# Opening norm statistics, PE warm-up matmuls, and earlier prefetch of output-projection weights and residual tiles

A Trainium2 kernel in Tile, reviewed for correctness before it was run.

## The reference

~~~python
import math
import jax, jax.numpy as jnp
from jax import lax
import numpy as np
D_MODEL = 1024
BATCH = 1
SEQ = 1024
DEPTH = 2
N_A_LAYERS = DEPTH // 2
N_B_LAYERS = DEPTH - N_A_LAYERS
GLA_HEADS = 4
GLA_DK = D_MODEL // 2
GLA_DV = D_MODEL
GLA_HK = GLA_DK // GLA_HEADS
GLA_HV = GLA_DV // GLA_HEADS
GLA_GATE_RANK = 16
GLA_GATE_NORM = 16.0
GLA_CHUNK = 64
DIFF_HEADS = 8
DIFF_HD = D_MODEL // (2 * DIFF_HEADS)
DIFF_VD = 2 * DIFF_HD
DIFF_QK = DIFF_HEADS * 2 * DIFF_HD
DIFF_V = DIFF_HEADS * DIFF_VD
Q_BLOCK = 128
ROPE_THETA = 10000.0
D_FF = 2816
CONV_WIDTH = 3
EPS = 1e-6
kernel_name = 'yoco_gla_diffattn_convffn'
def rmsnorm(x, w):
    xf = x.astype(jnp.float32)
    y = xf * lax.rsqrt(jnp.mean(xf * xf, axis=-1, keepdims=True) + EPS)
    return (y * w.astype(jnp.float32)).astype(x.dtype)
def rope_tables(seq):
    pos = jnp.arange(seq, dtype=jnp.float32)
    inv = ROPE_THETA ** (-jnp.arange(0, DIFF_HD, 2, dtype=jnp.float32) / DIFF_HD)
    f = pos[:, None] * inv[None, :]
    emb = jnp.concatenate([f, f], axis=-1)
    return jnp.cos(emb), jnp.sin(emb)
def apply_rope(x, cos, sin):
    c = cos[None, :, None, None, :]
    s = sin[None, :, None, None, :]
    x1, x2 = jnp.split(x, 2, axis=-1)
    rot = jnp.concatenate([-x2, x1], axis=-1)
    return (x.astype(jnp.float32) * c + rot.astype(jnp.float32) * s).astype(x.dtype)
def gla_mix(h, w_qkvg, w_gk1, w_gk2, b_gk, onorm_w, w_o):
    B, S, _ = h.shape
    C = GLA_CHUNK
    N = S // C
    proj = h @ w_qkvg
    q, k, v, g = jnp.split(proj, [GLA_DK, 2 * GLA_DK, 2 * GLA_DK + GLA_DV], axis=-1)
    gk = jax.nn.log_sigmoid(((h @ w_gk1) @ w_gk2 + b_gk).astype(jnp.float32)) / GLA_GATE_NORM
    def heads_k(t):
        return t.astype(jnp.float32).reshape(B, N, C, GLA_HEADS, GLA_HK).transpose(0, 3, 1, 2, 4)
    q = heads_k(q) * (GLA_HK ** -0.5)
    k = heads_k(k)
    gk = heads_k(gk)
    v = v.astype(jnp.float32).reshape(B, N, C, GLA_HEADS, GLA_HV).transpose(0, 3, 1, 2, 4)
    b = jnp.cumsum(gk, axis=3)
    b_last = b[:, :, :, -1:, :]
    q_in = q * jnp.exp(b)
    k_in = k * jnp.exp(-b)
    k_end = k * jnp.exp(b_last - b)
    causal = jnp.tril(jnp.ones((C, C), dtype=bool))
    scores = jnp.einsum('bhncd,bhnjd->bhncj', q_in, k_in)
    scores = jnp.where(causal, scores, 0.0)
    o_intra = jnp.einsum('bhncj,bhnje->bhnce', scores, v)
    contrib = jnp.einsum('bhncd,bhnce->bhnde', k_end, v)
    decay = jnp.exp(b_last[:, :, :, 0, :])
    def step(state, inp):
        d, c = inp
        return d[..., None] * state + c, state
    init = jnp.zeros((B, GLA_HEADS, GLA_HK, GLA_HV), jnp.float32)
    _, s_prev = lax.scan(step, init, (jnp.moveaxis(decay, 2, 0), jnp.moveaxis(contrib, 2, 0)))
    s_prev = jnp.moveaxis(s_prev, 0, 2)
    o_inter = jnp.einsum('bhncd,bhnde->bhnce', q_in, s_prev)
    o = (o_intra + o_inter).transpose(0, 2, 3, 1, 4).reshape(B, S, GLA_HEADS, GLA_HV)
    o = rmsnorm(o.astype(h.dtype), onorm_w).reshape(B, S, GLA_DV)
    o = o * jax.nn.silu(g)
    return o @ w_o
def shared_kv(h, kv_norm_w, w_kv, cos, sin):
    B, S, _ = h.shape
    kv = rmsnorm(h, kv_norm_w) @ w_kv
    k, v = jnp.split(kv, [DIFF_QK], axis=-1)
    k = apply_rope(k.reshape(B, S, DIFF_HEADS, 2, DIFF_HD), cos, sin)
    v = v.reshape(B, S, DIFF_HEADS, DIFF_VD)
    return k, v
def diff_attn(h, k_sh, v_sh, w_q, lam_p, subln_w, w_o, lam_init, cos, sin):
    B, S, _ = h.shape
    q = apply_rope((h @ w_q).reshape(B, S, DIFF_HEADS, 2, DIFF_HD), cos, sin)
    lp = lam_p.astype(jnp.float32)
    lam = jnp.exp(jnp.sum(lp[0] * lp[1])) - jnp.exp(jnp.sum(lp[2] * lp[3])) + lam_init
    nqb = S // Q_BLOCK
    qb = jnp.moveaxis(q.reshape(B, nqb, Q_BLOCK, DIFF_HEADS, 2, DIFF_HD), 1, 0)
    kpos = jnp.arange(S)
    scale = DIFF_HD ** -0.5
    def block(args):
        qblk, i = args
        s = jnp.einsum('bqhcd,bkhcd->bhcqk', qblk, k_sh).astype(jnp.float32) * scale
        qpos = i * Q_BLOCK + jnp.arange(Q_BLOCK)
        mask = kpos[None, :] <= qpos[:, None]
        s = jnp.where(mask[None, None, None], s, -jnp.inf)
        p = jax.nn.softmax(s, axis=-1)
        a = p[:, :, 0] - lam * p[:, :, 1]
        return jnp.einsum('bhqk,bkhe->bqhe', a.astype(v_sh.dtype), v_sh)
    o = lax.map(block, (qb, jnp.arange(nqb)))
    o = jnp.moveaxis(o, 0, 1).reshape(B, S, DIFF_HEADS, DIFF_VD)
    o = rmsnorm(o, subln_w) * (1.0 - lam_init)
    return o.reshape(B, S, DIFF_V) @ w_o
def conv_ffn(h, w_in, conv_w, conv_b, w_out):
    S = h.shape[1]
    u = h @ w_in
    up = jnp.pad(u, ((0, 0), (CONV_WIDTH - 1, 0), (0, 0)))
    c = sum(up[:, j:j + S, :] * conv_w[j] for j in range(CONV_WIDTH)) + conv_b
    a, g = jnp.split(c, 2, axis=-1)
    return (jax.nn.silu(g) * a) @ w_out
def setup_inputs(seed: int = 0) -> dict:
    key = jax.random.key(seed)
    ks = jax.random.split(key, 24)
    def nrm(k, shape, scale):
        return jax.random.normal(k, shape, jnp.float32) * scale
    def gain(k, shape):
        return 1.0 + 0.02 * jax.random.normal(k, shape, jnp.float32)
    D = D_MODEL
    return {
        'x': nrm(ks[0], (BATCH, SEQ, D), 1.0),
        'attn_norm_w': gain(ks[1], (DEPTH, D)),
        'ffn_norm_w': gain(ks[2], (DEPTH, D)),
        'gla_w_qkvg': nrm(ks[3], (N_A_LAYERS, D, 2 * GLA_DK + 2 * GLA_DV), D ** -0.5),
        'gla_w_gk1': nrm(ks[4], (N_A_LAYERS, D, GLA_GATE_RANK), D ** -0.5),
        'gla_w_gk2': nrm(ks[5], (N_A_LAYERS, GLA_GATE_RANK, GLA_DK), GLA_GATE_RANK ** -0.5),
        'gla_b_gk': nrm(ks[6], (N_A_LAYERS, GLA_DK), 0.1),
        'gla_onorm_w': gain(ks[7], (N_A_LAYERS, GLA_HV)),
        'gla_w_o': nrm(ks[8], (N_A_LAYERS, GLA_DV, D), GLA_DV ** -0.5),
        'kv_norm_w': gain(ks[9], (D,)),
        'w_kv': nrm(ks[10], (D, DIFF_QK + DIFF_V), D ** -0.5),
        'diff_w_q': nrm(ks[11], (N_B_LAYERS, D, DIFF_QK), D ** -0.5),
        'diff_lambda': nrm(ks[12], (N_B_LAYERS, 4, DIFF_HD), 0.1),
        'diff_subln_w': gain(ks[13], (N_B_LAYERS, DIFF_VD)),
        'diff_w_o': nrm(ks[14], (N_B_LAYERS, DIFF_V, D), DIFF_V ** -0.5),
        'ffn_w_in': nrm(ks[15], (DEPTH, D, 2 * D_FF), D ** -0.5),
        'ffn_conv_w': nrm(ks[16], (DEPTH, CONV_WIDTH, 2 * D_FF), CONV_WIDTH ** -0.5),
        'ffn_conv_b': nrm(ks[17], (DEPTH, 2 * D_FF), 0.02),
        'ffn_w_out': nrm(ks[18], (DEPTH, D_FF, D), D_FF ** -0.5),
        'final_norm_w': gain(ks[19], (D,)),
    }
def reference(x, attn_norm_w, ffn_norm_w, gla_w_qkvg, gla_w_gk1, gla_w_gk2, gla_b_gk, gla_onorm_w, gla_w_o,
              kv_norm_w, w_kv, diff_w_q, diff_lambda, diff_subln_w, diff_w_o,
              ffn_w_in, ffn_conv_w, ffn_conv_b, ffn_w_out, final_norm_w):
    S = x.shape[1]
    cos, sin = rope_tables(S)
    h = x
    k_sh = None
    v_sh = None
    for l in range(DEPTH):
        if l == N_A_LAYERS:
            k_sh, v_sh = shared_kv(h, kv_norm_w, w_kv, cos, sin)
        a_in = rmsnorm(h, attn_norm_w[l])
        if l < N_A_LAYERS:
            h = h + gla_mix(a_in, gla_w_qkvg[l], gla_w_gk1[l], gla_w_gk2[l], gla_b_gk[l], gla_onorm_w[l], gla_w_o[l])
        else:
            j = l - N_A_LAYERS
            lam_init = 0.8 - 0.6 * math.exp(-0.3 * l)
            h = h + diff_attn(a_in, k_sh, v_sh, diff_w_q[j], diff_lambda[j], diff_subln_w[j], diff_w_o[j], lam_init, cos, sin)
        h = h + conv_ffn(rmsnorm(h, ffn_norm_w[l]), ffn_w_in[l], ffn_conv_w[l], ffn_conv_b[l], ffn_w_out[l])
    return rmsnorm(h, final_norm_w)
_drawn_inputs = setup_inputs
def setup_inputs(seed=0):
    import zlib
    import numpy as np
    out = dict(_drawn_inputs(seed))
    spreads = {}
    factors = {'ffn_norm_w': 2.716,
     'gla_onorm_w': 3.798,
     'kv_norm_w': 3.954,
     'diff_subln_w': 5.78,
     'final_norm_w': 2.83}
    for name, (base, spread) in spreads.items():
        noise = np.random.default_rng([zlib.crc32(name.encode()), seed]).standard_normal(out[name].shape)
        drawn = base * np.exp(spread * noise) if base else spread * noise
        out[name] = __import__('jax').numpy.asarray(drawn.astype(out[name].dtype))
    for name, factor in factors.items():
        out[name] = (out[name] * factor).astype(out[name].dtype)
    return out
~~~

## The kernel before

This version passed the check below.

Parts that the change does not touch are left out, as marked.

~~~python
import math
from collections import deque
from contextlib import ExitStack
import concourse.bass as bass
import concourse.tile as tile
from concourse import mybir
from concourse._compat import with_exitstack
F32 = mybir.dt.float32
F32R = mybir.dt.float32r
BF16 = mybir.dt.bfloat16
AF = mybir.ActivationFunctionType
ALU = mybir.AluOpType
AX = mybir.AxisListType
P = 128
S = 1024
D = 1024
ND = D // P
NB = S // P
HALF = 512
EPS = 1e-6
GH, GK, GV, GR = 4, 128, 256, 16
AH, HD, VD = 8, 64, 128
HR = HD // 2
DFF = 2816
NF = DFF // P
NSLOT = 44
DORD = (0, 4, 1, 5, 2, 6, 3, 7)
T256 = 7
WIN = 4
LASTF = 4
EX = 2
SK = 1
PF = (4, 4)
WHEN = {1: "22", 2: "t1", 4: "t2", 6: "t3", 8: "t4"}
CV = (2, 3, 4, 5)
VGP = 4
OGP = 4
LAM_INIT = 0.8 - 0.6 * math.exp(-0.3 * 1)
NEG = -3.0e38
G_ATTN0, G_FFN0, G_FFN1, G_KV, G_ATTN1, G_FINAL = range(6)
@with_exitstack
def trunk(
    ctx: ExitStack,
    tc: tile.TileContext,
    xT: bass.AP,
    gains: bass.AP,
    gk1: bass.AP,
    gk2: bass.AP,
    bgk: bass.AP,
    onorm: bass.AP,
    w_gla: bass.AP,
    w_go: bass.AP,
    w_in: bass.AP,
    conv: bass.AP,
    w_out: bass.AP,
    w_v: bass.AP,
    w_k: bass.AP,
    w_q: bass.AP,
    lam_p: bass.AP,
    subln: bass.AP,
    w_do: bass.AP,
    cos_t: bass.AP,
    sin_t: bass.AP,
    ident_t: bass.AP,
    maskb_t: bass.AP,
    out: bass.AP,
):
    nc = tc.nc
    PE, ACT, DVE, POOL = nc.tensor, nc.scalar, nc.vector, nc.gpsimd
    const = ctx.enter_context(tc.tile_pool(name="const", bufs=1))
    up = ctx.enter_context(tc.tile_pool(name="up", bufs=NSLOT))
    sm = ctx.enter_context(tc.tile_pool(name="sm", bufs=3))
    banks = ctx.enter_context(ExitStack())
    pp = banks.enter_context(tc.tile_pool(name="pp", bufs=8, space=bass.MemoryType.PSUM))
    dram = ctx.enter_context(tc.tile_pool(name="dram", bufs=1, space=bass.MemoryType.DRAM))
# ... lines 76 to 79 left out
    def U(name, dt=F32):
        return up.tile([P, 1026], dt, tag="u", name=uid(name))[:, 0:1024]
    def rawtile(name):
        return up.tile([P, 1024], F32, tag="raw", name=uid(name), bufs=4)
    def PS(name):
        return pp.tile([P, 512], F32, tag="p", name=uid(name))
    def PS2(name):
        return pp.tile([P, 1024], F32, tag="p2", name=uid(name), bufs=2)
    def pool_of_banks(name, n):
        nonlocal pp
        banks.close()
        pp = banks.enter_context(tc.tile_pool(name=name, bufs=n, space=bass.MemoryType.PSUM, reuse_waits="tile"))
# ... lines 92 to 101 left out
    gains_sb = const.tile([P, 6, ND], F32, name="gains_sb")
    nc.sync.dma_start(gains_sb, gains.rearrange("p (g d) -> p g d", g=6))
    ones = const.tile([P, P], F32, name="ones")
    POOL.memset(ones, 1.0)
    nhalf = const.tile([P, NB], F32, name="nhalf")
    POOL.memset(nhalf, -0.5)
# ... lines 108 to 110 left out
    for c in range(1):
        plan.append((gk1, None))
    for hd in range(GH):
        for j in range(6):
            plan.append((w_gla[hd * 6 + j], None))
    for d in range(ND):
        plan.append((w_go[DORD[d]], None))
    def plan_ffn(l):
        plan.append((*(w_in[l, q * NF + i] for i in range(2) for q in range(2)), "pair"))
# ... lines 120 to 135 left out
    LOADS, AHEAD, WENG = 3, 2, DVE
# ... lines 137 to 144 left out
    def emit_split(eng=None):
# ... lines 146 to 152 left out
        if g == "pair":
            pair.append(pieces(*raws) if len(raws) == 2 else pieces_by_form(raws[0:2], raws[2:4]))
            emit_piece()
            return
# ... lines 157 to 197 left out
    def pieces_by_form(*raws):
        held[0] = True
        xs = [sums(*r) for r in raws]
        for q in (0, 1):
# ... lines 202 to 211 left out
    def emit_piece():
        ready.append(next(pair[0]))
    def prefetch(n, eng=None):
        while len(ready) < n and (pair or loaded or nxt[0] < len(plan)):
            emit_split(eng)
        while nxt[0] < len(plan) and (not loaded and not held[0] if plan[nxt[0]][-1] == "pair" else
                                      len(loaded) + len(ready) < max(n, LOADS)):
            emit_load()
    def take():
        prefetch(1)
        r = ready.popleft()
        prefetch(AHEAD)
        return r
    def proj_half(w, X, hf, ps=None, ks=range(ND)):
        wh, wl = (t.rearrange("p (k n) -> p k n", k=ND) for t in w)
        o = PS("pf") if ps is None else ps
        for k in ks:
            xh, xl = X[k]
# ... lines 230 to 237 left out
    def rsqrt_begin(ssq_ps, n, width, eps=None):
        m = sm.tile([P, NB], F32, tag="rs_m", name=uid("rs_m"))[:, 0:width]
        y0 = sm.tile([P, NB], F32, tag="rs_y", name=uid("rs_y"))[:, 0:width]
        if eps is None:
            DVE.tensor_scalar(out=m, in0=ssq_ps, scalar1=1.0 / n, scalar2=EPS, op0=ALU.mult, op1=ALU.add)
        else:
            stt(DVE, m, ssq_ps, 1.0 / n, eps, ALU.mult, ALU.add)
        tt(POOL, y0, m, nhalf[:, 0:width], ALU.pow)
        return m, y0
    def rsqrt_end(y, width, m, y0):
        t = sm.tile([P, NB], F32, tag="rs_t", name=uid("rs_t"))[:, 0:width]
        tt(DVE, t, m, y0, ALU.mult)
        tt(DVE, t, t, y0, ALU.mult)
        DVE.tensor_scalar(out=t, in0=t, scalar1=-0.5, scalar2=1.5, op0=ALU.mult, op1=ALU.add)
        tt(DVE, y, y0, t, ALU.mult)
    def bcast_rows(col8, sl):
        ps = PS("rb")
        for i, b in enumerate(range(sl.start // P, sl.stop // P)):
            PE.matmul(ps[:, i * P:(i + 1) * P], col8[:, b:b + 1].broadcast_to([P, P]), ident, start=True, stop=True)
        return ps
    def fine(eng, o, a, b, op):
        for c in range(0, 1024, 256 if eng is POOL else 1024):
            q = slice(c, c + 256 if eng is POOL else 1024)
            tt(eng, o[:, q], a[:, q], b[:, q], op)
    def split(x, scale=1.0, eng=DVE):
        xh = U("xh", F32R)
        xl = U("xl", F32R)
        ACT.activation(xh, x, AF.Copy, scale=scale)
        if eng is POOL:
            fine(POOL, xl, x, xh.bitcast(F32), ALU.subtract)
        else:
            lo_of(DVE, xl, x, xh, scale)
        return xh, xl
    class Norm:
        pool_adds = ND - 1
        def __init__(self, g=None, want_split=True):
            self.X, self.n, self.g, self.want = [], 0, g, want_split
        def add(self, x):
            d = self.n
            self.n += 1
            if self.want:
                self.X.append(split(x, scale=1.0 if self.g is None else gain(self.g, d)))
            if d == 0:
                self.acc = U("ssq")
                tt(POOL, self.acc, x, x, ALU.mult)
            else:
                sq = U("sq")
                ACT.activation(sq, x, AF.Square)
                tt(POOL if d < self.pool_adds else DVE, self.acc, self.acc, sq, ALU.add)
        def finish1(self):
            st = PS("st")
            for b in range(NB):
                PE.matmul(st[:, b:b + 1], self.acc[:, b * P:(b + 1) * P], ones[:, 0:1], start=True, stop=True)
            self.rtok = sm.tile([P, NB], F32, tag="rtok", name=uid("rtok"), bufs=2)
            rsqrt_small(self.rtok, st[:, 0:NB], D, NB)
        def finish2(self):
            self.rbc = U("rbc")
            for hf in range(2):
                DVE.tensor_copy(self.rbc[:, H(hf)], bcast_rows(self.rtok, H(hf)))
    class Wide:
        def __init__(self, g, hs):
            self.g, self.hs, self.x = g, hs, {}
            self.acc = U("ssq")
            self.rtok = sm.tile([P, NB], F32, tag="rtok", name=uid("rtok"), bufs=2)
            self.f = {q: [] for q in ("11", "21", "22", "t1", "t2", "t3", "t4")}
        def add(self, d, hf, x):
            self.x[d] = x
            a, b = self.acc[:, H(hf)], x[:, H(hf)]
            nc.sync.dma_start(self.hs[d][:, H(hf)], b)
            if d == DORD[0]:
                ACT.activation(a, b, AF.Square)
            else:
                sq = U("sq")[:, 0:HALF]
                ACT.activation(sq, b, AF.Square)
                tt(DVE, a, a, sq, ALU.add)
        def begin(self, hf):
            st = PS("st")
            for b in range(4 * hf, 4 * hf + 4):
                PE.matmul(st[:, b:b + 1], self.acc[:, b * P:(b + 1) * P], ones[:, 0:1], start=True, stop=True)
            self.rs = rsqrt_begin(st[:, 4 * hf:4 * hf + 4], D, 4)
        def end(self, hf):
            rsqrt_end(self.rtok[:, 4 * hf:4 * hf + 4], 4, *self.rs)
# ... lines 320 to 341 left out
    class Late:
        def __init__(self, g, hs):
            self.g, self.hs, self.X, self.begun, self.ps = g, hs, [None] * ND, set(), {}
            self.acc = U("ssq")
            self.rtok = sm.tile([P, NB], F32, tag="rtok", name=uid("rtok"), bufs=2)
            self.rbc = U("rbc")
        def add(self, d, sl, x):
            if sl == H(0) and self.hs is not None:
                nc.sync.dma_start(self.hs[d], x)
            a, x = self.acc[:, sl], x[:, sl]
            if sl not in (H(0), H(1)) or sl.start in self.begun:
                sq = U("sq")[:, 0:sl.stop - sl.start]
                ACT.activation(sq, x, AF.Square)
                tt(DVE, a, a, sq, ALU.add)
            else:
                self.begun.add(sl.start)
                ACT.activation(a, x, AF.Square)
            if self.X[d] is None:
                self.X[d] = (U("xh", F32R), U("xl", F32R)) if self.g is None else U("hg")
# ... lines 361 to 369 left out
        def begin(self, sl):
            st = PS("st")
            b0, b1 = sl.start // P, sl.stop // P
            for b in range(b0, b1):
                PE.matmul(st[:, b:b + 1], self.acc[:, b * P:(b + 1) * P], ones[:, 0:1], start=True, stop=True)
            self.rs = rsqrt_begin(st[:, b0:b1], D, b1 - b0)
        def end(self, sl):
            b0, b1 = sl.start // P, sl.stop // P
            rsqrt_end(self.rtok[:, b0:b1], b1 - b0, *self.rs)
        def spread(self, sl):
            ps = bcast_rows(self.rtok, sl)[:, 0:sl.stop - sl.start]
            if self.g is None:
                DVE.tensor_copy(self.rbc[:, sl], ps)
                return
            ACT.activation(self.rbc[:, sl], ps, AF.Copy)
            for q in range(0, sl.stop - sl.start, 256):
                self.ps[sl.start + q] = ps[:, q:q + 256]
        def finish2(self, sl):
            self.spread(sl)
            if self.g is not None:
                for q in range(sl.start, sl.stop, 256):
                    self.write(slice(q, q + 256), range(ND), (2, 5))
        def write(self, sl, ds, pool):
            for d in ds:
                if d % 2 == 0:
                    self.o = U("ho")[:, 0:512].rearrange("p (d t) -> p d t", d=2)
                o = self.o[:, d % 2]
                if d in pool:
                    tt(POOL, o, self.X[d][:, sl], self.rbc[:, sl], ALU.mult)
                else:
                    tt(DVE, o, self.X[d][:, sl], self.ps[sl.start], ALU.mult)
                if d % 2 == 1:
                    nc.sync.dma_start(out.rearrange("d p t -> p d t")[:, d - 1:d + 1, sl], self.o)
    hs = [[dram.tile([P, S], F32, name=f"hs{l}_{d}") for d in range(ND)] for l in range(2)]
    td = [[dram.tile([P, 7, 2, HALF], F32, name=f"td{l}_{j}") for j in range((NF // 2 + 1) // 2)] for l in range(2)]
    nm = Norm(G_ATTN0)
    X = nm.X
    tps, qps = [PS("pf"), PS("pf")], [PS("pf"), PS("pf")]
    AHEAD, LOADS = 0, 0
    for d in range(ND):
        t = U("x")
        nc.sync.dma_start(t, xT[d])
        nm.add(t)
        if d == 0:
            ws = take()
        for hf in range(2):
            if d == 0:
                proj_half(ws, X, hf, tps[hf], [d])
                continue
            for j, x in enumerate(X[d]):
                PE.matmul(tps[hf], wg[:, d], x[:, H(hf)], start=False, stop=(d == ND - 1 and j == 1))
        if d == 0:
            wg, wgl = (t.rearrange("p (k n) -> p k n", k=ND) for t in ws)
            DVE.tensor_copy(wg[:, 1:, 96:96 + GR], wgl[:, 1:, 0:GR].bitcast(F32))
            wq = take()
        for hf in range(2):
            proj_half(wq, X, hf, qps[hf], [d])
        if d == 5:
            LOADS = 3
            prefetch(0)
    AHEAD = 2
    prefetch(1)
    del ws, wg, wgl
    ident = const.tile([P, P], F32, name="ident")
    nc.sync.dma_start(ident, ident_t)
    g2raw = U("g2raw")[:, 0:512]
    nc.sync.dma_start(g2raw, gk2)
    g2h = U("g2h", F32R)[:, 0:512]
    ACT.activation(g2h, g2raw, AF.Copy)
    lo_of(DVE, g2h[64:96], g2raw[64:96], g2h[64:96])
    bgk_sb = const.tile([P, GH], F32, name="bgk_sb")
    nc.sync.dma_start(bgk_sb, bgk)
    on_bc = U("on_bc")[:, 0:GV]
# ... lines 443 to 447 left out
    class Decay:
        def __init__(self, hd):
            self.hd = hd
        def gate(self):
# ... lines 452 to 454 left out
            for hf in range(2):
                gp = PS("gp")
                PE.matmul(gp, g2h[:, self.hd * P:(self.hd + 1) * P], T[:, H(hf)], start=True, stop=True)
                ACT.activation(ab[:, H(hf)], gp, AF.Abs, bias=bias)
                DVE.tensor_scalar(out=self.mn[:, H(hf)], in0=gp, scalar1=bias, scalar2=0.0, op0=ALU.add, op1=ALU.min)
            ACT.activation(ab, ab, AF.Exp, scale=-1.0)
            ACT.activation(ab, ab, AF.Ln, bias=1.0)
            tt(POOL, self.mn, self.mn, ab, ALU.subtract)
        def scan(self):
            b = self.b = U("b")
            for n in range(NB):
                tk = slice(n * P, (n + 1) * P)
                DVE.tensor_tensor_scan(out=b[:, tk], data0=ones, data1=self.mn[:, tk], initial=0.0,
                                       op0=ALU.mult, op1=ALU.add)
            self.dm = U("dm")
            tt(POOL, blocks(self.dm), blocks(b), blocks(b)[:, :, 63:64].broadcast_to([P, NB, P]), ALU.subtract)
        def exps(self):
# ... lines 472 to 475 left out
            self.dec = sm.tile([P, NB], F32, tag="dec", name=uid("dec"), bufs=2)
            DVE.tensor_copy(self.dec, blocks(self.b)[:, :, P - 1])
    class Head:
# ... lines 479 to 496 left out
        def k(self, hf):
# ... lines 498 to 500 left out
            else:
                prefetch(VGP)
            self.kps.append(proj_half(self.w, X, hf))
        def k_out(self):
            self.km = U("kr")
            for hf in range(2):
                tt(DVE, self.km[:, H(hf)], self.kps[hf], nm.rbc[:, H(hf)], ALU.mult)
            del self.kps, self.qps, self.w
        def decayed(self, dk):
            self.dec = dk.dec
# ... lines 511 to 517 left out
        def vg(self, n):
            if n == 0:
                self.ws = [take() for _ in range(4)]
            ps = PS("vg")
            tk = slice(n * P, (n + 1) * P)
            for k in range(ND):
                xh, xl = X[k]
                wh = self.ws[k // 2][0][:, H(k % 2)]
                wl = self.ws[k // 2][1][:, H(k % 2)]
                PE.matmul(ps, xh[:, tk], wh, start=(k == 0), stop=False)
                PE.matmul(ps, xh[:, tk], wl, start=False, stop=False)
                PE.matmul(ps, xl[:, tk], wh, start=False, stop=(k == ND - 1))
            if n == NB - 1:
                del self.ws
            c = slice((n % 4) * GV, (n % 4 + 1) * GV)
            rt = nm.rtok[:, n:n + 1]
# ... lines 534 to 536 left out
            sg = sm.tile([P, GV], F32, tag="t256", name=uid("sg"), bufs=T256)
# ... lines 538 to 542 left out
        def scores(self, n):
            tk = slice(n * P, (n + 1) * P)
            wk = PS("wk")
            PE.matmul(wk[:, 0:P], self.km[:, tk], self.qm[:, tk], start=True, stop=True)
            if n < NB - 1:
                PE.transpose(wk[:, P:2 * P], self.ke[:, tk], ident)
            sc = sm.tile([P, P], F32, tag="t128", name=uid("sc"), bufs=5)
# ... lines 550 to 553 left out
            if n < NB - 1:
                ket = sm.tile([P, P], F32, tag="t128", name=uid("ket"), bufs=5)
                DVE.tensor_copy(ket, wk[:, P:2 * P])
            self.a[n] = sc, ket, wk
        def outputs(self, n):
# ... lines 559 to 562 left out
            if n < NB - 1:
                PE.matmul(wk[:, 2 * P:4 * P], ket, v, start=True, stop=True)
            if i % 2 == 0:
                self.o = PS("op")
            o = self.o[:, (i % 2) * GV:(i % 2 + 1) * GV]
            PE.matmul(o, sc, v, start=True, stop=(n == 0))
            if n > 0:
                PE.matmul(o, self.qi[:, tk], self.st, start=False, stop=True)
            if n < NB - 1:
                s = sm.tile([P, GV], F32, tag="t256", name=uid("state"), bufs=T256)
# ... lines 573 to 577 left out
            if i == 0:
                self.ssq[j] = sm.tile([P, NB], F32, tag="ossq", name=uid("ossq"), bufs=2)
            junk = sm.tile([P, GV], F32, tag="t256", name=uid("junk"), bufs=T256)
            ACT.activation(junk, o, AF.Square, accum_out=self.ssq[j][:, i:i + 1])
            w = self.W[j][:, i * GV:(i + 1) * GV]
            tt(DVE, w, o, w, ALU.mult)
        def norm(self, j):
            ro = sm.tile([P, NB], F32, tag="ro", name=uid("ro"), bufs=2)
# ... lines 586 to 589 left out
        def turn(self, j):
            og = self.og[j] = U("og")
            for e in range(2):
                tp = PS("tp")
                for i in range(4):
                    PE.transpose(tp[:, i * P:(i + 1) * P], self.W[j][:, i * GV + e * P:i * GV + (e + 1) * P], ident)
                DVE.tensor_copy(og[:, H(e)], tp)
    od = [dram.tile([P, 2, S], F32, name=f"od{i}") for i in range(GH - 1)]
    def spill(hd, head, j):
        if hd < GH - 1:
            nc.sync.dma_start(od[hd][:, :, H(j)], head.og.pop(j).rearrange("p (e t) -> p e t", e=2))
    decs = [Decay(hd) for hd in range(GH)]
    hds = [None] * GH
    def begin(hd):
        hds[hd] = Head(hd)
    side = {}
    def after(hd, u, f, *a):
        side.setdefault(12 * hd + u, []).append((f, a))
    def gate_rank():
# ... lines 609 to 611 left out
        ACT.activation(T, tf, AF.Copy)
        lo_of(DVE, T[32:64], tf[32:64], T[32:64])
    T = U("T", F32R)
    after(0, 1, nm.finish1)
    after(0, 3, nm.finish2)
    after(0, 3, gate_rank)
    for f, u in ((lambda: hds[0].q_out(), 3), (lambda: hds[0].k_out(), 3), (decs[0].gate, 4), (decs[0].scan, 5),
                 (decs[0].exps, 6), (lambda: hds[0].decayed(decs[0]), 6)):
        after(0, u, f)
    for hd in range(GH):
        lag = 3 if hd == 0 else 0
        def call(name, *a, hd=hd):
            getattr(hds[hd], name)(*a)
        if hd > 0:
            after(hd, 1, call, "q_out")
            after(hd, 3, call, "k_out")
            after(hd, 3, lambda hd=hd: hds[hd].decayed(decs[hd]))
        for n in range(NB):
            after(hd, 5 + n + lag, call, "scores", n)
            after(hd, 6 + n + lag, call, "outputs", n)
        for j in range(2):
            after(hd, 9 + 4 * j + lag, call, "norm", j)
            after(hd, 11 + 4 * j + lag, call, "turn", j)
            after(hd, 11 + 4 * j + lag, lambda hd=hd, j=j: spill(hd, hds[hd], j))
        if hd < GH - 1:
            after(hd, 8, decs[hd + 1].gate)
            after(hd, 10, decs[hd + 1].scan)
            after(hd, 11, decs[hd + 1].exps)
    O = []
    def og_load(k):
        t = rawtile("ogr")
        nc.sync.dma_start(t, od[k // 2][:, k % 2])
        O.append(split(t))
    for k in range(OGP):
        after(GH - 1, 12 - OGP + k, og_load, k)
    def run_side(u):
        for f, a in side.pop(u, ()):
            f(*a)
    for hd in range(GH):
        begin(hd)
        for u in range(12):
            if u < 2:
                hds[hd].q(u)
            elif u < 4:
                hds[hd].k(u - 2)
            else:
                hds[hd].vg(u - 4)
            run_side(12 * hd + u)
    del X
    nf = Wide(G_FFN0, hs[0])
    wos = [take() for _ in range(4)]
    pss = [PS("wo") for _ in range(4)]
    for k in range(ND - 2):
        for d in range(4):
            proj_half(wos[d], O, 0, pss[d], [k])
        run_side(12 * GH + k)
        if k + OGP < ND - 2:
            og_load(k + OGP)
    prev = hds[GH - 1]
    for e in range(2):
        oh, ol = U("oh", F32R), U("ol", F32R)
        for j in range(2):
            src = prev.og[j][:, H(e)]
            ACT.activation(oh[:, H(j)], src, AF.Copy)
            lo_of(DVE, ol[:, H(j)], src, oh[:, H(j)])
        O.append((oh, ol))
    hx = []
    for hf in range(2):
        for d in range(ND):
            if hf == 0:
                hx.append(U("h"))
                nc.sync.dma_start(hx[d], xT[DORD[d]])
                if d >= 4:
                    wos.append(take())
            elif d == ND - 1:
                prefetch(PF[0])
            t = hx[d]
            ps = proj_half(wos[d], O, hf, *((pss[d], range(ND - 2, ND)) if hf == 0 and d < 4 else ()))
            tt(DVE, t[:, H(hf)], ps, t[:, H(hf)], ALU.add)
            nf.add(DORD[d], hf, t)
            if hf == 1:
                wos[d] = None
                if d == 1:
                    nf.begin(0)
                elif d == 2:
                    nf.end(0)
                elif 3 <= d < 7:
                    nf.factor0(d - 3)
                    nf.factor0(d + 1)
    del O, wos, pss, t, hx
    cv = const.tile([P, 2, 2 * NF, 4], F32, name="cv")
    nc.sync.dma_start(cv, conv.rearrange("p (l f c) -> p l f c", l=2, c=4))
    def ffn(l, nm, g):
        nonlocal AHEAD
        nonlocal LOADS
        F = nm.f
        FS = ("11", "t2", "21", "t3", "t1", "t4", "22")
        up_tiles = {}
        def mid(i, n, o):
            ua, ug = up_tiles[i]
            a1, a2, g1, g2 = (t[:, 2 + q * HALF:2 + (q + 1) * HALF] for t in (ua, ug) for q in range(2))
            if i < 2:
                if n == 0:
                    ACT.activation(g1, o, AF.Copy)
                elif n == 2:
# ... lines 717 to 746 left out
        def product(i, n):
            if n == 0:
                ut = [up.tile([P, 1026], F32, tag="u", name=uid("u")) for _ in range(2)]
# ... lines 750 to 752 left out
            w = take()
            o = PS("pf")
            fs = F[FS[n]]
            for k in range(ND // 2):
# ... lines 757 to 786 left out
        def spill_m():
            for dst, src in spills:
                nc.sync.dma_start(dst, src.rearrange("p (n t) -> p n t", n=2) if len(dst.shape) == 3 else src)
            spills.clear()
        def mix(i):
# ... lines 792 to 803 left out
        NJ = NF // 2
        CG = (2, 4, 6, 7, 10)
        SRC = (0, 1, 5, 4, 3, 6, 2)
        E, O, lp, rp, rraw, acc, ht = {}, {}, {}, {}, {}, {}, []
        t1, t2, t3 = {}, {}, {}
        def load_w(f):
            t = (O if f % 2 else E)[f // 2] = U("wo")
            nc.sync.dma_start(t, w_out[l, f])
        def load_r(n, j):
            if (n, j) != (0, NJ - 1):
                r = rraw[n, j] = rawtile("tr")
                k = min(2, NJ - j)
                nc.sync.dma_start(r[:, 0:k * HALF].rearrange("p (e t) -> p e t", e=k), td[l][j // 2][:, SRC[n], 0:k])
        def factors(n, j):
# ... lines 818 to 820 left out
            elif n == 1:
                x = U("ws")[:, H(0)]
                tt(DVE, x, a[0], a[1], ALU.subtract)
            elif n == 2:
# ... lines 825 to 829 left out
            elif n == 4:
                x = a[0]
                tt(DVE, x, b[0], x, ALU.subtract)
                del E[j]
            elif n == 5:
                x = b[1]
            else:
                x = b[0]
                del O[j]
            lp[n, j] = halves(x, "lp")
            rp[n, j] = halves(rraw[n, j - j % 2][:, H(j % 2)], "rp")
            if j % 2 == 1 or j == NJ - 1:
                del rraw[n, j - j % 2]
        def unit(n, j, d, sl=H(0)):
            if (n, d) not in acc:
                acc[n, d] = PS("out")
            o, w, x = acc[n, d][:, sl], lp[n, j], rp[n, j]
            xh, xl = x[:, sl], x[:, HALF + sl.start:HALF + sl.stop]
            wh, wl = w[:, d * P:(d + 1) * P], w[:, HALF + d * P:HALF + (d + 1) * P]
# ... lines 849 to 852 left out
        def shared(d, part):
# ... lines 854 to 863 left out
            if d % 2 == 1:
                del t1[d // 2], t2[d // 2], t3[d // 2]
        def gather(n, d, sl=H(0)):
            o = acc.pop((n, d))
            if n < 3:
                t = (t1, t2, t3)[n]
# ... lines 870 to 884 left out
        AHEAD = WIN
# ... lines 886 to 894 left out
        for i in range(2, NF):
            for p, n in enumerate(range(7)):
                if i == NF - 1:
                    AHEAD, LOADS = min(WIN, 6 - p), 0
# ... lines 899 to 905 left out
                if i == NF - 1:
                    del F[FS[n]]
                if i == 2:
                    (conv_a, conv_g0, conv_g1, conv_a, conv_g0, conv_g1, lambda i: spill_m())[p](p // 3)
# ... lines 910 to 920 left out
        for g_, (n, j) in enumerate(steps):
# ... lines 922 to 935 left out
            if 19 <= g_ < 19 + ND:
                t = U("h")
                nc.sync.dma_start(t, hs[l][g_ - 19])
                ht.append(t)
            e = 0 if n < 6 else min(max(j - 1, 0), EX)
            while nl < min(g_ + 4 + e, len(steps) - 1):
                nl += 1
                if steps[nl][1] % 2 == 0:
                    load_r(*steps[nl])
            while nf_ < min(g_ + 2 + e, len(steps) - 1):
                nf_ += 1
                factors(*steps[nf_])
            if n == 4 and j == NJ - 1:
                sink = Late(g, hs[1] if l == 0 else None)
            if n == 6:
                AHEAD, LOADS = 2, 3
                if j > 5:
                    prefetch(min(4, j - 5))
                if j >= NJ - LASTF:
                    continue
            for d in range(4):
                unit(n, j, d)
            del lp[n, j], rp[n, j]
            if n == 3 and 1 <= j < 9:
                shared((j - 1) % 4, (j - 1) // 4)
# ... lines 961 to 963 left out
            if l == 1 and n == 6 and j == NJ - LASTF - 1:
                for d in range(4):
                    x = ht[d][:, H(0)]
                    tt(DVE, x, acc.pop((n, d)), x, ALU.add)
            if n == 5 and j < ND:
                sink.add(j, H(1), ht[j])
# ... lines 970 to 993 left out
    AHEAD = 2
    lp = U("lp")[:, 0:4 * HD].rearrange("p (a d) -> p a d", a=4)
    nc.sync.dma_start(lp, lam_p.rearrange("p (a d) -> p a d", a=4))
    sub_sb = const.tile([P, 1], F32, name="sub_sb")
    nc.sync.dma_start(sub_sb, subln)
    maskb = const.tile([P, P], BF16, name="maskb")
    identb = const.tile([P, P], BF16, name="identb")
# ... lines 1001 to 1004 left out
    X = nkv.X
    pool_of_banks("pa", 4)
    ls = sm.tile([P, 2], F32, tag="ls", name="ls", bufs=1)
# ... lines 1008 to 1011 left out
    le = sm.tile([P, 2], F32, tag="le", name="le", bufs=1)
    ACT.activation(le, ls, AF.Exp)
    nlam = const.tile([P, 1], F32, name="nlam")
    tt(DVE, nlam, le[:, 1:2], le[:, 0:1], ALU.subtract)
    DVE.tensor_scalar(out=nlam, in0=nlam, scalar1=-LAM_INIT, scalar2=None, op0=ALU.add)
    sub_w = const.tile([P, 1], F32, name="sub_w")
    DVE.tensor_scalar(out=sub_w, in0=sub_sb, scalar1=1.0 - LAM_INIT, scalar2=None, op0=ALU.mult)
    vd = [dram.tile([NB, P, 512], F32, name=f"vd{c}") for c in range(2)]
    kd = [dram.tile([P, S], F32, name=f"kd{i}") for i in range(AH)]
    qd = [dram.tile([P, S], F32, name=f"qd{i}") for i in range(AH)]
    def v_block(c, n, ws):
        vp = PS("vp")
        tk = slice(n * P, (n + 1) * P)
        for k in range(ND):
            xh, xl = X[k]
            wh = ws[k // 2][0][:, H(k % 2)]
            wl = ws[k // 2][1][:, H(k % 2)]
            PE.matmul(vp, xh[:, tk], wh, start=(k == 0), stop=False)
            PE.matmul(vp, xh[:, tk], wl, start=False, stop=False)
# ... lines 1031 to 1037 left out
    def v_unit(c, k, n):
# ... lines 1039 to 1041 left out
        if k == NB - 1:
            del vws[c]
        return vp
    pend = []
    for c in range(2):
        for k, n in enumerate((4, 5, 6, 7, 0, 1, 2, 3)):
            pend.append((c, n, v_unit(c, k, n)))
            if k >= 4:
                prefetch(k - 3 if c == 0 else 2)
            if c == 0 and k == 0:
                nkv.finish1(H(0))
            if c == 0 and k == 2:
                nkv.finish2(H(0))
            v_out(*pend.pop(0))
    del pend
    cosr = U("cosr")
    sinr = U("sinr")
# ... lines 1059 to 1063 left out
    def rope_end(eng=None):
        eng = eng or SIDE
        while stores:
            nc.sync.dma_start(*stores.popleft())
        while tails:
            dst, y, xw = tails.popleft()
            fine(eng, xw, xw, sinr, ALU.mult)
# ... lines 1071 to 1094 left out
    class Attn:
        def __init__(self, hh):
            self.qk, self.raw = {}, {}
            self.p, self.ah, self.al, self.sp, self.sq = {}, {}, {}, {}, {}
            self.hh = hh
        def load(self, j):
# ... lines 1101 to 1112 left out
        def begin(self):
            self.osb = U("osb")
            self.ss = sm.tile([P, NB], F32, tag="ss", name=uid("ss"), bufs=2)
            self.s1, self.s2 = (sm.tile([P, NB], F32, tag="s2", name=uid("s2"), bufs=4) for _ in range(2))
        def scores(self, i):
            L = (i + 1) * P
# ... lines 1119 to 1124 left out
            for t in range(nch):
                l = min(L - t * HALF, HALF)
                n = max(l, 256)
                diag = t == nch - 1
# ... lines 1129 to 1133 left out
            for c in range(2):
                PE.matmul(sps[c][-1][:, l - P:l], identb, maskb, start=False, stop=True)
        def weights(self, i):
            L = (i + 1) * P
            sps, ts = self.sp.pop(i)
            mx = sm.tile([P, 2], F32, tag="mx", name=uid("mx"))
            if L <= HALF:
                e = U("e")
                es = [e[:, H(0)], e[:, H(1)]]
                DVE.reduce_max(mx, ts[0].rearrange("p (c k) -> p c k", c=2)[:, :, 0:L], axis=AX.X, negate=True)
            else:
                es = [U("e"), U("e")]
            for c, s in enumerate((self.s1, self.s2)):
                if L > HALF:
                    DVE.reduce_max(mx[:, c:c + 1], sps[c][:, 0:L], axis=AX.X, negate=True)
                ACT.activation(es[c][:, 0:L], sps[c][:, 0:L], AF.Exp, bias=mx[:, c:c + 1], accum_out=s[:, i:i + 1])
            self.p[i] = es
        def combine(self, i):
            L = (i + 1) * P
            es = self.p[i]
            rc = sm.tile([P, 2], F32, tag="rc", name=uid("rc"))
# ... lines 1155 to 1164 left out
        def turn(self, i):
            p, j = divmod(i, 2)
            a = self.p.pop(i)[0]
            for t in range((i + 4) // 4):
                nbk = min(4, i + 1 - 4 * t)
                tp = PS("tp")
                for b in range(nbk):
                    kb = 4 * t + b
# ... lines 1173 to 1178 left out
        def values(self, p):
            pv = PS("pv")
            nk = 2 * p + 2
            ah, al = self.ah.pop(p), self.al.pop(p)
# ... lines 1183 to 1188 left out
            sq = sm.tile([P, 256], F32, tag="t256", name=uid("osq"), bufs=T256)
            ACT.activation(sq, pv[:, 0:256], AF.Square)
            ACT.activation(self.osb[:, p * 256:(p + 1) * 256], pv[:, 0:256], AF.Copy)
            self.sq[p] = sq
        def squares(self, p):
            st = PS("sv")
            sq = self.sq.pop(p)
            for j in range(2):
                PE.matmul(st[:, j:j + 1], sq[:, j * P:(j + 1) * P], ones[:, 0:1], start=True, stop=True)
            DVE.tensor_copy(self.ss[:, 2 * p:2 * p + 2], st[:, 0:2])
        def norm1(self):
            self.ro = sm.tile([P, NB], F32, tag="ro", name=uid("ro"), bufs=2)
# ... lines 1201 to 1207 left out
    osp = [dram.tile([P, S], F32, name=f"osp{i}") for i in range(AH - 2)]
# ... lines 1209 to 1222 left out
    def wo_unit(g, d, hf, ks=range(4)):
# ... lines 1224 to 1231 left out
        if ops[u] is None:
            ops[u] = PS("dwo")
        o = ops[u]
        sl = H(hf)
# ... lines 1236 to 1247 left out
        if hf == 1:
            if e == 1:
                del wdo[g, j]
            if d == ND - 1:
                on[4 * g:4 * g + 4] = [None] * 4
    steps = AH * NB
    OE = POOL
    KQE, OL, OS, RS, WOB, RE = 46, 45, 46, 47, 48, DVE
    AHEAD, LOADS = 1, 2
# ... lines 1257 to 1259 left out
    SIDE = DVE
# ... lines 1261 to 1264 left out
    WENG, SIDE = DVE, POOL
    fill = {s: [] for s in range(-2, steps)}
    def spread(units, s0, s1):
        n = s1 - s0 + 1
        for s in range(n):
            fill[s0 + s] += units[len(units) * s // n:len(units) * (s + 1) // n]
    spread([u for a in range(2, AH) for u in kq_units(a)], -2, KQE)
    fill[KQE + 1].append((rope_end, RE))
    fill[KQE + 1].append((rope_end,))
    spread([(o_load, q) for q in range(4)], OL, OL + 1)
    spread([(o_split,) for q in range(4)], OS, OS + 1)
    fill[RS] += [(residual, d) for d in DORD]
    spread([(o_load, q) for q in (4, 5)], steps - 4, steps - 3)
    spread([(wo_unit, 0, d, hf) for d in DORD for hf in range(2)], WOB, steps - 1)
    for s in range(-2, steps + 5):
        a, i = divmod(s + 2, NB)
# ... lines 1281 to 1333 left out
        if s == steps - 1:
            AHEAD, LOADS, WENG = 1, 3, DVE
# ... lines 1336 to 1338 left out
        if steps <= s < steps + 3:
            for d in DORD[2 * (s - steps):2 * (s - steps) + 2]:
                wo_unit(1, d, 0, range(3))
    on.append(last[1])
# ... lines 1343 to 1356 left out
    AHEAD = 2
# ... lines 1358 to 1417 left out
_INS = ["xT", "gains", "gk1", "gk2", "bgk", "onorm", "w_gla", "w_go", "w_in", "conv", "w_out", "w_v", "w_k", "w_q",
        "lam_p", "subln", "w_do", "cos_t", "sin_t", "ident_t", "maskb_t"]
def kernel(**inputs):
# ... lines 1421 to 1426 left out
    for name in _INS:
        arrays[f"in_{name}"] = a[name]
        args.append(nc.dram_tensor(f"in_{name}", a[name].shape, mybir.dt.from_np(a[name].dtype),
                                   kind="ExternalInput").ap())
    args.append(nc.dram_tensor("out_0", (ND, P, S), F32, kind="ExternalOutput").ap())
# ... lines 1432 to 1437 left out
~~~

## The change

The change shortens the start of the kernel and the hand-over from the GLA heads to the output projection. The sum of squares of the first norm moves off GpSimd: ScalarE squares every block, VectorE adds, and the first square is put off until the second block. Fourteen matmuls of `ones` keep TensorE busy while the first loads arrive, so its clock has already been raised when real work starts. The third and fourth `w_go` weights are split during the last head's final units, and the residual blocks of `xT` are requested up to four ahead.

~~~diff
--- before.py
+++ after.py
@@ -34,8 +34,10 @@
 WHEN = {1: "22", 2: "t1", 4: "t2", 6: "t3", 8: "t4"}
 CV = (2, 3, 4, 5)
 VGP = 4
 OGP = 4
+WARM = 14
+HXP = 4
 LAM_INIT = 0.8 - 0.6 * math.exp(-0.3 * 1)
 NEG = -3.0e38
 G_ATTN0, G_FFN0, G_FFN1, G_KV, G_ATTN1, G_FINAL = range(6)
 @with_exitstack
@@ -268,23 +270,25 @@
         else:
             lo_of(DVE, xl, x, xh, scale)
         return xh, xl
     class Norm:
-        pool_adds = ND - 1
         def __init__(self, g=None, want_split=True):
             self.X, self.n, self.g, self.want = [], 0, g, want_split
         def add(self, x):
             d = self.n
             self.n += 1
             if self.want:
                 self.X.append(split(x, scale=1.0 if self.g is None else gain(self.g, d)))
             if d == 0:
+                self.x0 = x
+                return
+            if d == 1:
                 self.acc = U("ssq")
-                tt(POOL, self.acc, x, x, ALU.mult)
-            else:
-                sq = U("sq")
-                ACT.activation(sq, x, AF.Square)
-                tt(POOL if d < self.pool_adds else DVE, self.acc, self.acc, sq, ALU.add)
+                ACT.activation(self.acc, self.x0, AF.Square)
+                del self.x0
+            sq = U("sq")
+            ACT.activation(sq, x, AF.Square)
+            tt(DVE, self.acc, self.acc, sq, ALU.add)
         def finish1(self):
             st = PS("st")
             for b in range(NB):
                 PE.matmul(st[:, b:b + 1], self.acc[:, b * P:(b + 1) * P], ones[:, 0:1], start=True, stop=True)
@@ -405,8 +409,11 @@
     nm = Norm(G_ATTN0)
     X = nm.X
     tps, qps = [PS("pf"), PS("pf")], [PS("pf"), PS("pf")]
     AHEAD, LOADS = 0, 0
+    ws = PS("warm")
+    for _ in range(WARM):
+        PE.matmul(ws[:, 0:P], ones, ones, start=True, stop=True)
     for d in range(ND):
         t = U("x")
         nc.sync.dma_start(t, xT[d])
         nm.add(t)
@@ -641,8 +648,10 @@
     def og_load(k):
         t = rawtile("ogr")
         nc.sync.dma_start(t, od[k // 2][:, k % 2])
         O.append(split(t))
+    after(GH - 1, 10, prefetch, 3)
+    after(GH - 1, 11, prefetch, 4)
     for k in range(OGP):
         after(GH - 1, 12 - OGP + k, og_load, k)
     def run_side(u):
         for f, a in side.pop(u, ()):
@@ -678,10 +687,11 @@
     hx = []
     for hf in range(2):
         for d in range(ND):
             if hf == 0:
-                hx.append(U("h"))
-                nc.sync.dma_start(hx[d], xT[DORD[d]])
+                while len(hx) < min(d + HXP, ND):
+                    hx.append(U("h"))
+                    nc.sync.dma_start(hx[-1], xT[DORD[len(hx) - 1]])
                 if d >= 4:
                     wos.append(take())
             elif d == ND - 1:
                 prefetch(PF[0])
~~~

## The check

The check is the build for the chip, then a run in the instruction-level simulator with its race detector on. The run must end, and the outputs must be finite and agree with the reference within bounds. The ways it can end:

A. it passes
B. a data race: two accesses to the same memory (SBUF, PSUM or DRAM) that nothing orders, a PSUM bank conflict among them
C. a semaphore race: a wait that different increments can meet, or an increment or clear that is not ordered with a wait and can change what the wait sees
D. deadlock or hang: instructions wait on each other for ever, whether the build finds the cycle, the simulator stops, or the run times out
E. NaN or inf turns up in an output or on the way
F. wrong values: finite, but they differ from the reference by more than the check allows
G. a read of memory that was never written or still holds another tile's data, or an access out of bounds
H. the build refuses the kernel: no space, an operand or instruction that the hardware rules do not allow, or a check of the builder such as low-precision accumulation
I. the chip stops the program with an error

## The review, before the run

**`Norm.add`.** At d = 0 it stores `self.x0 = x` and returns. At d = 1 it writes `self.acc` with `ACT.activation(self.acc, self.x0, AF.Square)`, drops `x0`, then adds the square of block 1. Blocks 2 to 7 each add one square, so the sum has eight terms, as before.
- `split` writes fresh `xh` and `xl` tiles, so `x0` still holds raw, ungained data when it is squared.
- The cost is one `u` slot held for one more trip, at a time when few of the 44 are in use.
- `finish1` is queued by `after(0, 1, nm.finish1)`, after all eight adds. The ACT-to-DVE edges on `sq` and `acc` are ordinary tile dependencies.
- ScalarE already squared seven of the eight blocks, so the numerics barely move.
- No line shown still uses the removed `pool_adds`.

**Warm-up.** `ones` is a [128,128] F32 tile, memset earlier by POOL.
- The output `ws[:, 0:P]` takes 512 bytes of one 2 KiB bank. Each matmul has start and stop set, so nothing accumulates onto stale data.
- All fourteen write the same cells from one engine. The Trainium skill's PSUM page says matmul writes land in issue order. No other engine touches the tile, so no bank conflict arises.
- Banks: `warm` 1, `tps` 2 and `qps` 2 make 5 of 8. `warm` has no reader, so its bank frees after the last matmul.
- The name `ws` is rebound by `ws = take()` at d = 0, before `proj_half(ws, ...)` uses it.

**`prefetch(3)` and `prefetch(4)`.** After the four takes in `vg(0)` of head 3, `ready` holds go0 and go1, and `loaded` holds go2.
- `prefetch(3)` splits go2.
- `prefetch(4)` finds `loaded` empty, and `emit_split` must load for itself. The first `take()` with `LOADS = 0` already relies on this.
- No "pair" entry is reached, since eight `w_go` entries come first. After the four `wos` takes the state is again two ready and one loaded, as before, so weight order is unchanged.

**`u` slots at head 3, unit 10.** My count is X 16, head weights 8, head tiles about 4, W 2, `on_bc` and similar about 2, O 6 and ready 6, which is 44 of 44.
- A split may therefore have to wait. The slots it waits for come free at `vg(7)`, which releases X and `self.ws`, 24 in all.
- `vg(7)` needs no new `u` tile: `W[1]` was first written at n = 4. It needs only PSUM and `sm` tiles, so the wait ends.
- `raw` and `u` are both filled in code order, so those two tags close no cycle.

**`hx`.** `xT[DORD[len(hx) - 1]]` is evaluated after the append, so `hx[i]` receives block `DORD[i]`. At d = 4 all eight are requested, and `hx[d]` always exists when read.
- Slots at d = 4: O 16, `hx` 8, go 14, `acc` 1 and `sq` 1, which is 40.
- At d = 5 go7 makes 42.
- From d = 6 the first FFN weight pieces also want slots. `hx[7]` now precedes the first piece, so that prefix needs one slot more than before.
- The full set before `sq` of d = 7 is the same as in the passing version. The hf = 1 matmuls for d = 0 and 1 need no `u` slot and can free four more.

The least trusted place is this slot pressure at d = 6, because the number of temporaries in `pieces_by_form` is not shown. A failure there would be a slot cycle found at build.

Shapes, dtypes and DRAM ordering are otherwise untouched. `od` spills of heads 0 to 2 are read at unchanged places in the code, and `xT` is an input only.

Chances: A 88%, B 1%, C 1%, D 6%, E 0.5%, F 1%, G 1%, H 1%, I 0.5%.

Forecast: A

## The result

The version passed the check. It also gave the right result on a Trainium2 chip.

## Which parts matter

Each of these was run through the same check:

- the change without its part at lines 409 to 409 (from `for d in range(ND):`) of the kernel before: passed the check
- the change without its part at lines 682 to 683 (from `hx.append(U("h"))`) of the kernel before: passed the check

## Why

The version passed the check and gave the right result on a Trainium2 chip. The change also passed with the warm-up insertion before `for d in range(ND):` left out, and with the `hx` part left out. Neither part is therefore needed to keep the rest legal. The norm part and the two `prefetch` lines were in every version run after the change, and neither was left out on its own.

**The sum of squares.** The early `return` at d = 0 stands after `self.n += 1` and after `self.X.append(split(...))`. The split pair exists, the counter moves, and only the square is put off. At d = 1 `ACT.activation(self.acc, self.x0, AF.Square)` starts the sum, and the code falls through to the square and add of block 1. The total has eight terms. `self.x0` is the loaded tile, which `split` reads but does not write, so the norm's gain does not enter the square.

Two small slips would have broken it. Ending the d = 1 branch with its own `return` would drop one block of eight. `rtok` would then be too large by about sqrt(8/7), or 7 percent, for inputs of equal spread. Returning before the append would leave `X` empty when `proj_half(ws, X, hf, tps[hf], [d])` reads `X[0]` at d = 0, so tracing would stop with an index error. Neither was run.

**The warm-up.** `ones` is filled by `POOL.memset(ones, 1.0)` earlier in the code, so the matmuls depend on a written tile. All fourteen write `ws[:, 0:P]` from one engine with `start=True, stop=True`. Nothing reads that tile, so its contents never reach a result. With `tps` and `qps` it makes five banks of eight. Issuing them into a slice of `tps` after its accumulation had opened would have risked the sums: the Trainium skill's PSUM page says a starting matmul clears the written-bits of the whole bank in its quadrants. That was not run.

**Weight order.** After head 3's four takes in `vg(0)`, two `w_go` weights are ready and one is loaded. `prefetch(3)` splits the loaded one and `prefetch(4)` loads and splits the next. The four `wos` takes then bring the state back to two ready and one loaded. `ready` stays first in, first out, so each `proj_half(wos[d], ...)` gets its own weight.

**Slots at head 3.** In code order, `prefetch(3)` runs on the side of unit 10, and `vg(7)` follows in unit 11. If the split of the third `w_go` weight finds no free `u` slot, it is the waiter. Among the holders are X and the head's `ws`, whose last readers are the matmuls of `vg(7)`. Those need a PSUM bank and small tiles, but no `raw` slot and apparently no new `u` slot. A few banks, such as that of `scores(5)`, wait for `outputs(5)`, which follows `vg(7)`; as far as the printed lines show, the other banks of the eight are released by earlier work, so the holder can go ahead of the waiter. Had `vg(7)` needed a fresh `u` tile, it would have queued behind the waiting split, and a cycle could have closed; this was not run.

**Residual tiles.** `xT[DORD[len(hx) - 1]]` is evaluated after the append, so `hx[i]` holds block `DORD[i]`. Without the `- 1` every block would be displaced and the eighth index would fall off the tuple. Four tiles are requested at d = 0 and one each at d = 1 to 4. The pass of the full version shows that the extra early slots fit.

**Not settled.** The exact slot occupancy is not shown, because lifetimes and several helper bodies lie in omitted lines. No run shows whether the split at unit 10 really waits, how many slots were spare, or whether any part saved time.

## On a chip

A simulator pass leaves open how real timing falls, here whether fourteen small matmuls bring TensorE to its warm clock: the Trainium skill's TensorE page gives a free-running window of about 3.4 µs and says the warm-up point varies from run to run. The right result on the chip settles the values of that run, but no time is shown.

## The review in hindsight

The forecast was right. If the split at unit 10 does wait, the step that matters is "`vg(7)` needs no new `u` tile", so the slots it waits for can still come free; no run shows whether it waits.

One step was looser than it reads: "`raw` and `u` are both filled in code order, so those two tags close no cycle." Code order within each tag does not alone exclude a cycle, since a holder may be freed only by later work. The sound reason is that `vg(7)`, the later work in question, takes no `raw` slot either.

The counts of 40 and 42 also leave out `prev.og`, still named by `prev`, and so assume without saying it that a tile is released at its last access. The pass agrees with the conclusion but does not confirm those numbers.

## What to carry to other kernels

When weights or tiles are requested earlier, find the work that frees the slots they may wait for, and check that this work needs no slot of the same tag behind the waiter. When the first term of a running sum is put off, count the terms and confirm that the skipped trip still does its other work. Give throwaway warm-up matmuls a PSUM tile of their own, with no reader and no open accumulation in the bank.
